# A change to a kernel

A Trainium2 kernel in Tile. Each change is traced through the code before it is run; then its result is given, and at the end why.

## The inputs

From the reference program:

~~~python
D_MODEL = 1024
BATCH = 1
SEQ = 256
DEPTH = 2
GRID_W = 64
CTX_LEN = 256
F32 = jnp.float32
N_EVEN = (DEPTH + 1) // 2
N_ODD = DEPTH // 2
A_HEADS = 4
A_DK = 128
A_DV = 128
A_WIDTH = A_HEADS * A_DK
A_CHUNK = 64
A_IN = 5 * A_WIDTH
B_HEADS = 8
B_KV_HEADS = 2
B_HEAD_DIM = 64
B_QW = B_HEADS * B_HEAD_DIM
B_KVW = B_KV_HEADS * B_HEAD_DIM
B_IN = B_QW + 2 * B_KVW
B_WINDOW = 128
B_BLOCK = 128
ROPE_BASE = 10000.0
EVEN_IN = A_IN + B_IN
EVEN_OUT = A_HEADS * A_DV + B_QW
C_GROUP = 16
C_GROUPS = 32
C_WIDTH = C_GROUP * C_GROUPS
C_STATE = 64
R_HEADS = 8
R_HEAD = 64
R_WIDTH = R_HEADS * R_HEAD
R_LORA_W = 64
R_LORA_A = 64
R_LORA_G = 128
R_SPLITS = (R_WIDTH, R_WIDTH, R_WIDTH, R_LORA_W, R_LORA_W, R_LORA_A, R_LORA_A, R_LORA_G)
R_IN = sum(R_SPLITS)
ODD_IN = C_WIDTH + R_IN
ODD_OUT = C_WIDTH + R_WIDTH
D_FF = 2816
N_EXPERTS = 8
TOP_K = 2
E_FF = 2816
DEEPNORM_ALPHA = (2 * DEPTH) ** 0.25
DEEPNORM_BETA = (8 * DEPTH) ** -0.25
LN_EPS = 1e-5
RWKV_GN_EPS = 64e-5
~~~

The reference program's inputs, by name, type and shape:

~~~text
x: float32 [1, 256, 1024]
c: float32 [1, 1024]
ctx: float32 [1, 256, 1024]
c_ctx: float32 [1024]
ada_w: float32 [2, 1024, 6144]
ada_b: float32 [2, 6144]
ln_g: float32 [2, 2, 1024]
ln_b: float32 [2, 2, 1024]
ev_w_in: float32 [1, 1024, 3328]
ev_w_out: float32 [1, 1024, 1024]
hg_lb: float32 [1, 512]
hg_norm_g: float32 [1, 512]
attn_sink: float32 [1, 8]
ffn_w_gate: float32 [1, 1024, 2816]
ffn_w_up: float32 [1, 1024, 2816]
ffn_w_down: float32 [1, 2816, 1024]
od_w_in: float32 [1, 1024, 2432]
od_w_out: float32 [1, 1024, 1024]
s5_lam_re: float32 [1, 2, 32, 64]
s5_lam_im: float32 [1, 2, 32, 64]
s5_log_dt: float32 [1, 2, 32]
s5_b_re: float32 [1, 32, 64, 16]
s5_b_im: float32 [1, 32, 64, 16]
s5_c_re: float32 [1, 32, 16, 64]
s5_c_im: float32 [1, 32, 16, 64]
s5_d: float32 [1, 512]
s5_glu_w: float32 [1, 512, 512]
rwkv_mu: float32 [1, 1920]
rwkv_w0: float32 [1, 2, 512]
rwkv_w2: float32 [1, 2, 64, 512]
rwkv_a0: float32 [1, 2, 512]
rwkv_a2: float32 [1, 2, 64, 512]
rwkv_g2: float32 [1, 128, 512]
rwkv_k_k: float32 [1, 512]
rwkv_k_a: float32 [1, 512]
rwkv_r_k: float32 [1, 8, 64]
rwkv_ln_g: float32 [1, 512]
rwkv_ln_b: float32 [1, 512]
moe_router_w: float32 [1, 1024, 8]
moe_router_b: float32 [1, 8]
moe_w_gate: float32 [1, 8, 1024, 2816]
moe_w_up: float32 [1, 8, 1024, 2816]
moe_w_down: float32 [1, 8, 2816, 1024]
~~~

## The kernel

This version passes the check below. Parts that the changes do not touch are left out, as marked.

~~~python
from contextlib import ExitStack
import numpy as np
import concourse.bass as bass
import concourse.tile as tile
from concourse import mybir
F32 = mybir.dt.float32
F32R = mybir.dt.float32r
I32 = mybir.dt.int32
U32 = mybir.dt.uint32
AF = mybir.ActivationFunctionType
OP = mybir.AluOpType
AX = mybir.AxisListType
PSUM = bass.MemoryType.PSUM
D = 1024
KB = 8
T = 512
FF = 2816
FB = 22
NE = 8
MRAW = 8
# ... lines 21 to 34 left out
def layout(inp):
# ... lines 36 to 46 left out
    for h in range(4):
        for s in (0, 512, 1024):
            order.append(np.arange(s + h * 128, s + h * 128 + 128))
        order.append(np.arange(1536 + h * 128, 1536 + h * 128 + 128))
    for h in range(4):
        order.append(np.arange(2048 + h * 128, 2048 + h * 128 + 128))
    for j in range(4):
        order.append(np.concatenate([np.arange(2560 + j * 64, 2560 + j * 64 + 64),
                                     np.arange(2560 + (4 + j) * 64, 2560 + (4 + j) * 64 + 64)]))
    order.append(np.arange(3072, 3200))
    order.append(np.arange(3200, 3328))
# ... lines 58 to 80 left out
    wg, wu = (f[n][0].reshape(NE, KB, 128, FF) for n in ("moe_w_gate", "moe_w_up"))
    wd = f["moe_w_down"][0].reshape(NE, FB, 128, D)
    up = []
    for c in range(6):
        f0, f1 = c * 512, min(c * 512 + 512, FF)
        for w in (wg, wu):
            ku = 4 if c < 5 else 8
            for k in range(0, KB, ku):
                up.append(w[:, k:k + ku, :, f0:f1].transpose(0, 2, 1, 3).reshape(NE, 128, 2048))
    dn = [wd[:, n:n + 2].transpose(0, 2, 1, 3).reshape(NE, 128, 2048) for n in range(0, FB, 2)]
    a["moe_w"] = np.stack(up + dn, 1)
    a["moe_router_w"] = f["moe_router_w"][0].reshape(KB, 128, NE).transpose(1, 0, 2)
# ... lines 93 to 101 left out
def constants():
# ... lines 103 to 110 left out
    neg[:, 0] = np.where(i[None] <= i[:, None], 0.0, -1e30)
    neg[:, 1] = np.where(i[None] >= i[:, None], 0.0, -1e30)
# ... lines 113 to 120 left out
    inv = (np.float32(10000.0) ** (-np.arange(16, dtype=np.float32) / np.float32(16))).astype(np.float32)
    ang = np.concatenate([(pos // 64).astype(np.float32)[:, None] * inv,
                          (pos % 64).astype(np.float32)[:, None] * inv], -1)
# ... lines 124 to 129 left out
    same = (i[:, None] // 64 == i[None] // 64)
# ... lines 131 to 143 left out
class Build:
# ... lines 145 to 150 left out
        if self.dumps is not None and name in self.a:
            self.nc.sync.dma_start(self.a[name], ap)
    def mm(self, out, lhsT, rhs, start, stop):
        self.nc.tensor.matmul(out, lhsT, rhs, start=start, stop=stop, skip_group_check=True)
# ... lines 155 to 157 left out
    def evac(self, out, in_):
        self.flip ^= 1
        if self.flip:
            self.nc.scalar.copy(out, in_)
        else:
            self.nc.vector.tensor_copy(out, in_)
    def split(self, pool, raw, shape, tag, bufs=None):
# ... lines 165 to 172 left out
            self.last_lo = self.nc.gpsimd.tensor_sub(lo, raw, hi.bitcast(F32)).ins
        return hi, lo
    def rstd(self, pool, var, n, eps, op=OP.add):
        V = self.nc.vector
        t = pool.tile([128, 4, n], F32, name="nwt", tag=f"nwt{n}", bufs=2)
        v, y, w, s = (t[:, i] for i in range(4))
# ... lines 179 to 187 stand in the diff
        raw = self.wraw.tile([128, kb, 128] if kb else [128, 2, 512], F32, name="wraw", tag="wraw")
        self.nc.sync.dma_start(raw, src)
        return raw
    def split_w(self, raw, shape):
        self.wsp.append(self.wsp.pop(0))
        return self.split(self.wsp[-1], raw, shape, "w")
    def gemm(self, out, raw, xh, xl, order=None):
# ... lines 195 to 197 left out
        for n, k in enumerate(order):
# ... lines 199 to 202 left out
    def rows(self, out, raws, act, tiles, first=True, last=True):
        for j, (n, raw) in enumerate(raws):
# ... lines 205 to 211 left out
    def gate_rows(self, pool, m, c, streams=(0, 1), bank=None):
        g = pool.tile([128, len(streams), D], F32, name="gb", tag="gb", bufs=1)
        for i, s in enumerate(streams):
# ... lines 215 to 221 left out
    def add_rows(self, pool, t, h, p, g, alpha=None, bufs=2):
        V = self.nc.vector
        hs = slice(h * 512, h * 512 + 512)
        x, z = self.x[t // 2][:, t % 2, hs], pool.tile([128, 512], F32, name="z", tag="z", bufs=bufs)
        V.tensor_mul(z, p, g[:, hs])
        if alpha is None:
            return V.tensor_add(x, x, z)
        V.scalar_tensor_tensor(x, x, alpha, z, op0=OP.mult, op1=OP.add)
    BANKS = dict(A=2, B=1, C=2, D=3)
# ... lines 231 to 234 left out
    def bank(self, use, name=None):
# ... lines 236 to 238 left out
        return self.ps.tile([128, 512], F32, name=name or use, tag=kind, bufs=self.BANKS[kind])
# ... lines 240 to 243 left out
    def psum_mx(self, name=None):
        return self.bank("mx", name)
    def psum_ax(self, name=None):
        return self.bank("ax", name)
    def run(self):
        tc, nc, a = self.tc, self.nc, self.a
        with ExitStack() as es:
            self.es = es
            self.per = es.enter_context(tc.tile_pool(name="per", bufs=1))
            self.ps = es.enter_context(tc.tile_pool(name="ps", bufs=1, space=PSUM))
# ... lines 254 to 256 left out
            self.wsp = [self.wes.enter_context(tc.tile_pool(name="wsp", bufs=2))]
            self.setup()
            if self.stop == 'rwkv':
                self.open_x()
                self.phase("dense")
                with tc.tile_pool(name="adap", bufs=1) as self.adap:
                    self.ada_bufs = 2
                    for _ in self.early():
# ... lines 265 to 268 left out
                with tc.tile_pool(name="hraw", bufs=1) as hr:
                    hs = self.make_h(self.new_h(), hr, self.x, lambda k, s: m[:, 8 + k, s:s + 1], lambda k, s: m[:, k, s:s + 1])
                self.save_x()
            else:
                hs, e1 = self.layer0()
            self.xes.close()
            self.layer1(hs, e1)
# ... lines 276 to 284 left out
    def setup(self):
        nc, a, per = self.nc, self.a, self.per
# ... lines 287 to 289 left out
        nc.gpsimd.iota(jp, pattern=[[1, 128]], base=0, channel_multiplier=-1)
# ... lines 291 to 309 left out
    def ada(self, l, chunks):
        nc, a = self.nc, self.a
        for n in chunks:
# ... lines 313 to 323 left out
            self.evac(row, p)
# ... lines 325 to 334 left out
    def ada_sums(self, l, chunks, streams):
        nc, a = self.nc, self.a
        ns = len(streams)
        for n in chunks:
            acc = self.adap.tile([128, ns, 512], F32, name="adas", tag="adar" if ns == 1 else "adas", bufs=1)
            for s in range(4):
                raw = self.adap.tile([128, 2, 512], F32, name="adaw", tag="adaw", bufs=self.ada_bufs)
                nc.sync.dma_start(raw, a["ada_w"][l, n, :, s * 2:s * 2 + 2])
                for k in range(2):
                    for i, st in enumerate(streams):
                        col = self.scol[:, s * 2 + k, st:st + 1]
                        if s == 0 and k == 0:
                            nc.scalar.activation(acc[:, i], raw[:, k], AF.Copy, scale=col)
# ... lines 348 to 353 left out
            for i, st in enumerate(streams):
# ... lines 355 to 358 left out
                nc.vector.reduce_sum(t, q.rearrange("p (b k) -> p b k", k=128), axis=AX.X)
# ... lines 360 to 364 left out
    def make_h(self, hs, rawp, tiles, scale, bias, streams=(0, 1), raws=None, bank=None, blocks=range(KB)):
        nc = self.nc
        V = nc.vector
# ... lines 368 to 391 left out
    def layer0(self):
# ... lines 393 to 403 left out
        hs = self.new_h()
# ... lines 405 to 411 left out
        yp = yes.enter_context(tc.tile_pool(name="yp", bufs=1))
# ... lines 413 to 415 left out
        mp = e2.enter_context(tc.tile_pool(name="mp", bufs=4, side="right"))
# ... lines 417 to 429 left out
        def ahead():
# ... lines 431 to 443 left out
        for _ in fill:
# ... lines 445 to 448 left out
        lp = e2.enter_context(tc.tile_pool(name="lnp", bufs=1, side="right"))
# ... lines 450 to 456 left out
        self.wsp.append(e2.enter_context(tc.tile_pool(name="wsq", bufs=2, side="right")))
        fill = self.early()
        hs, norm, tail = self.norm(lp, 0, 0, m, 24)
# ... lines 460 to 490 left out
        two = [up(f, slice(256, 512)) for f in range(2)]
# ... lines 492 to 496 left out
        for n, (f0, f1) in enumerate(parts):
# ... lines 498 to 507 left out
            if n == 3:
                for _ in fill:
                    pass
                hs, norm, tail = self.norm(lp, 0, 1, self.mod[1], 0)
# ... lines 512 to 523 left out
        for _ in tail((2, 3)):
# ... lines 525 to 566 left out
    def gla_head(self, mp, h, block, ahead=None):
        nc = self.nc
        V = nc.vector
# ... lines 570 to 572 left out
        nc.scalar.activation(q, pq, AF.Tanh, scale=0.5)
        V.scalar_tensor_tensor(q, q, 1.0, pq, op0=OP.add, op1=OP.mult)
# ... lines 575 to 630 left out
        S = [{}, {}]
# ... lines 632 to 649 left out
        nc.scalar.activation(gs, p, AF.Tanh, scale=0.5)
        V.scalar_tensor_tensor(gs, gs, 1.0, p, op0=OP.add, op1=OP.mult)
        po = self.psum_mx()
        for c in range(4):
            cs = slice(c * 128, c * 128 + 128)
            todo = [(att[:, cs], v[:, c])]
# ... lines 656 to 666 left out
        rs = self.rstd(mp, ss, 4, 1e-6)
# ... lines 668 to 677 left out
    def attention(self, mp, block):
        nc = self.nc
        V = nc.vector
# ... lines 681 to 703 left out
        h2 = lambda g: slice(g * 64, g * 64 + 64)
        for qt in range(4):
# ... lines 706 to 708 left out
            for j in range(4):
                ps = [self.psum_ax() for _ in range(2)]
# ... lines 711 to 740 left out
                po = self.psum_ax()
# ... lines 742 to 759 left out
    def norm(self, lp, l, i, m, c0, raws=None, rawp=None):
        nc = self.nc
        V = nc.vector
# ... lines 763 to 769 left out
        hs = self.new_h() if raws is None else None
        def norm(s):
            xt = [self.x[s][:, t] for t in range(2)]
            st = lp.tile([128, 2, 2, 6], F32, name="bst", tag="bst", bufs=2)
            mv = lp.tile([128, 2, 2], F32, name="mv", tag="mv", bufs=2)
# ... lines 775 to 779 left out
            rs = self.rstd(lp, mv[:, :, 1], 2, 1e-5)
            nb = lp.tile([128, 2], F32, name="nb", tag="nb", bufs=2)
# ... lines 782 to 785 left out
        def tail(tiles=range(4)):
# ... lines 787 to 796 left out
    def layer1(self, hs, e1):
# ... lines 798 to 801 left out
        yp = yes.enter_context(tc.tile_pool(name="yp1", bufs=1, side="right"))
# ... lines 803 to 832 left out
        before, inv = {}, {}
# ... lines 834 to 875 left out
        for n, _ in enumerate(units):
# ... lines 877 to 883 left out
        for _ in s5:
# ... lines 885 to 897 left out
        self.lnp = em.enter_context(tc.tile_pool(name="lnp1", bufs=1))
        mp = em.enter_context(tc.tile_pool(name="moe", bufs=1))
# ... lines 900 to 908 left out
        self.mraw = em.enter_context(tc.tile_pool(name="mraw", bufs=1, side="right"))
        self.ring = [self.mraw] * MRAW + [self.mx]
        first = [n for c in range(3) for n in [*range(c * 4, c * 4 + 4)] + ([20 + c * 2, 21 + c * 2] if c else [])]
        ahead = [self.moe_load(0, n) for n in first[:MRAW]]
        kp = em.enter_context(tc.tile_pool(name="mk", bufs=1, side="right"))
# ... lines 914 to 926 left out
        V = nc.vector
# ... lines 928 to 968 left out
        for n, _ in enumerate(fill()):
# ... lines 970 to 973 left out
        for _ in ops:
# ... lines 975 to 995 left out
        V = self.nc.vector
# ... lines 997 to 1014 left out
        V = nc.vector
        one = lambda n, shape: sp.tile(shape, F32, name=n, bufs=1)
# ... lines 1017 to 1066 left out
        V.scalar_tensor_tensor(t2, t2, 1.0, r, op0=OP.add, op1=OP.mult)
        poly(t3, t1, (2.443315711809948e-5, -1.388731625493765e-3, 4.166664568298827e-2, -0.5))
        V.tensor_scalar(t3, t3, 1.0, None, op0=OP.add)
        V.tensor_scalar(t1, k, -1.5, 0.25, op0=OP.add, op1=OP.mult)
        V.tensor_scalar(t1, t1, M, None, op0=OP.add)
        V.tensor_scalar(t1, t1, M, None, op0=OP.subtract)
        V.scalar_tensor_tensor(k, t1, -4.0, k, op0=OP.mult, op1=OP.add)
        odd, t5 = x, r
        V.tensor_scalar(odd, k, 1.0, None, op0=OP.is_equal)
        V.tensor_scalar(t5, k, 3.0, None, op0=OP.is_equal)
# ... lines 1077 to 1150 left out
    def s5_ops(self, sp):
        nc, a = self.nc, self.a
        V = nc.vector
# ... lines 1154 to 1161 left out
        for e in range(8):
            to, half = self.s5_dram[e // 2], e % 2
            ps = slice(e * 2, e * 2 + 2)
# ... lines 1165 to 1207 left out
    def s5(self, sp, yp):
        nc, a, tc = self.nc, self.a, self.tc
        V = nc.vector
        m4 = lambda n, shape: sp.tile(shape, F32, name=n, tag="m4", bufs=2)
        gl = []
        for e in range(8):
# ... lines 1214 to 1228 left out
            pv = self.psum_tp().rearrange("p (a d r c) -> p a d r c", a=2, d=2, r=2)
# ... lines 1230 to 1257 left out
            todo = []
# ... lines 1259 to 1306 left out
        V = self.nc.vector
        yh, yl = (y[:, b] for y in self.s_y)
        two = lambda x: x.rearrange("p (a b) -> p a b", b=64)
# ... lines 1310 to 1312 left out
    def rwkv_in(self, e1, rA, rB, block):
        nc, a, tc = self.nc, self.a, self.tc
        V = nc.vector
        rp = e1.enter_context(tc.tile_pool(name="rin", bufs=1))
# ... lines 1317 to 1354 left out
    def rwkv_prep(self, rA, rp, prep):
        nc, a = self.nc, self.a
        V = nc.vector
        one = lambda n, shape, p=rp: p.tile(shape, F32, name=n, bufs=1)
# ... lines 1359 to 1378 left out
        def lora(d, i):
# ... lines 1380 to 1385 left out
            rows = slice(d * 64, d * 64 + 64)
            ps = []
# ... lines 1388 to 1406 left out
        def decays(i):
            out = []
            for d in range(2):
# ... lines 1410 to 1412 left out
                nc.scalar.activation(od(aa, d), ch(pa), AF.Tanh, bias=half[:, 2 + d, i:i + 1], scale=0.5)
# ... lines 1414 to 1416 left out
                nc.scalar.activation(ex, cs, AF.Exp, scale=-0.5 * CW)
                nc.scalar.activation(cs, cs, AF.Exp, scale=0.5 * CW)
                out.append((aa, ex, cs))
            return out
        def keys(i):
            kk, sq = t2("rkk"), t2("rsk", bufs=1)
            nc.scalar.activation(kk, k[:, i], AF.Copy, scale=col[:, 0, i:i + 1])
            nc.scalar.square(sq, kk)
            p = self.psum_mx()
# ... lines 1426 to 1428 left out
            p = self.psum_mx()
# ... lines 1430 to 1433 left out
        def products(i, kk, parts):
            for d, (aa, ex, en) in enumerate(parts):
                X = rp.tile([128, 8, 4, 64], F32, name="rX", tag="rX", bufs=2)
# ... lines 1437 to 1439 left out
                V.tensor_mul(X[:, :, 0], ch(t), ch(en))
                V.scalar_tensor_tensor(X[:, :, 2, 1:], kko[:, :, 1:], -0.5, ch(ex)[:, :, :63], op0=OP.mult, op1=OP.mult)
                V.tensor_scalar(X[:, :, 2, 0:1], kko[:, :, 0:1], -0.5, None, op0=OP.mult)
                pg = self.psum_mx().rearrange("p (c t) -> p c t", t=64)
                for c in range(8):
                    for h in range(2):
                        hr = slice(h * 64, h * 64 + 64)
                        self.mm(pg[hr, c], X[hr, c, 0], X[hr, c, 2], True, True)
                G = t2("rG", [128, 8, 64], 1)
                V.tensor_mul(G, pg, tri[:, 0, None, :].to_broadcast([128, 8, 64]))
                nc.sync.dma_start(self.d_g[d, :, i].rearrange("c p t -> p c t"), G)
                nc.scalar.activation(aa, aa, AF.Identity, scale=ka[:, 0, i:i + 1], bias=ka[:, 1, i:i + 1])
                V.tensor_mul(ch(aa), ch(aa), od(k[:, i], d))
                V.tensor_mul(X[:, :, 1], ch(aa), ch(en))
                nc.scalar.copy(X[:, 4:, 3], od(ex, d)[:, 4:])
                V.tensor_copy(self.r_last[:, d, :, i:i + 1], ch(ex)[:, :, 63:64])
                dx = self.d_x[d][:, :, i].rearrange("c p x -> p c x")
                nc.sync.dma_start(dx[:, :4, :192], X[:, :4, :3].rearrange("p c s t -> p c (s t)"))
                nc.sync.dma_start(dx[:, 4:], X[:, 4:].rearrange("p c s t -> p c (s t)"))
# ... lines 1459 to 1462 left out
        for i in range(4):
            if i < 3:
                parts.append(decays(i + 1))
                prep(6 + i)
                kk.append(keys(i + 1))
            products(i, kk[i], parts[i])
    def rwkv_values(self, rB):
# ... lines 1470 to 1473 left out
        for t in range(4):
# ... lines 1475 to 1477 left out
            for d, x in enumerate((vt, rev)):
                pt = self.psum_mx()
# ... lines 1480 to 1484 left out
    TILES = [[(slice(0, 128), 64, 192)], [(slice(0, 64), 0, 64), (slice(64, 128), 192, 256)]]
    PLACE = {5: (0, slice(0, 64)), 6: (0, slice(64, 128)), 4: (1, slice(0, 64)), 7: (1, slice(64, 128))}
    def rwkv_gates(self, rV, rB):
        nc, a = self.nc, self.a
        V = nc.vector
        k, r, g2, col, bd = self.r_k, self.r_r, self.r_g2, self.rcol, self.bd
# ... lines 1491 to 1497 left out
        for n, pieces in enumerate(self.TILES):
            pg, pb = self.psum_mm(), self.psum_mx()
            f, c = self.r_f[:, n], self.r_c[:, n]
            for rows, t0, t1 in pieces:
                nc.sync.dma_start(c[rows], self.d_v[0][256 + t0:256 + t1])
                self.mm(pg[rows], self.r_tg[:, t0:t1], g2, True, True)
                for i in range(4):
                    self.mm(pb[rows, i * 2:i * 2 + 2], k[:, i, 256 + t0:256 + t1], bd[:, ::64], True, True)
            b = rV.tile([128, 8], F32, name="rbt", tag="rbt", bufs=2)
            nc.scalar.copy(f, pg)
            nc.scalar.copy(b, pb[:, :8])
# ... lines 1509 to 1513 left out
    def rwkv_inverse(self, es):
        nc = self.nc
        V = nc.vector
        rp = es.enter_context(self.tc.tile_pool(name="rinv", bufs=1, side="right"))
# ... lines 1518 to 1524 left out
        W = rp.tile([128, 32, 32], F32, name="rW", tag="rW", bufs=1)
        nc.scalar.copy(W, M[:, 0:32, 32:64].rearrange("p s t -> p t s"))
        nc.gpsimd.dma_start(dw[:, 32:64], W)
        P = rp.tile([128, 512], F32, name="rP", bufs=1)
        for m in (2, 4, 8, 16):
            nb = 32 // m
            step = 2 * m * 65
            def view(s0, t0, ns, nt):
                full = Mf[:, s0 * 64 + t0:]
                ap = full[:, 0:1]
                return bass.AP(tensor=ap.tensor, offset=ap.offset, ap=[ap.ap[0], [step, nb], [64, ns], [1, nt]])
            Pv = P[:, :nb * m * m].rearrange("p (b s t) -> p b s t", s=m, t=m)
            def tmp():
                t = rp.tile([128, 512], F32, name="rt", tag="rt", bufs=3)
                return t[:, :nb * m * m].rearrange("p (b s t) -> p b s t", s=m, t=m)
            bc = lambda ap, s, u: ap.to_broadcast([128, nb, s, u])
# ... lines 1541 to 1555 left out
        W = rp.tile([128, 32, 32], F32, name="rW", tag="rW", bufs=1)
        nc.scalar.copy(W, M[:, 0:32, 0:32].rearrange("p s t -> p t s"))
        nc.scalar.dma_start(dw[:, 0:32], W)
    SEQ = [[0, 1, 2, 3, 4, 5, 6, 7], [3, 2, 1, 0, 7, 6, 5, 4]]
    def unit_tiles(self, pool, apart=False):
        lk = pool.tile([128, 2, 4, 64], F32, name="lk", tag="lk", bufs=3 if apart else 6)
        zh = pool.tile([128, 4, 128], F32, name="zh", tag="zh", bufs=3 if apart else 6)
        return lk, zh
    def unit_before(self, i, d, rp, lk, zh, zp=None):
        nc = self.nc
        V = nc.vector
        tri = self.tri
        h2 = lambda h: slice(h * 64, h * 64 + 64)
        hi = h2(1)
        p128 = lambda n: self.psum_mx(n).rearrange("p (a b) -> p a b", a=4)
        ch = self.SEQ[d][i]
        lat = ch >= 4
        X = rp.tile([128, 4, 256], F32, name="uX", tag="uX", bufs=2)
        n = 256 if lat else 192
        nc.sync.dma_start(X[:, :, :n], self.d_x[d][ch][:, :, :n])
        if i:
            for h in range(2):
                nc.sync.dma_start(lk[h2(h), h], self.d_x[d][ch][h2(h), :, 128:192])
        bc = lambda ap: ap[:, None, :].to_broadcast([ap.shape[0], 4, 64])
        z = R = None
        if lat:
            t0 = (ch - 4) * 64
            r = self.r_r[:, :, t0:t0 + 64]
            R = zp.tile([128, 4, 64], F32, name="uRr", tag="uRr", bufs=6)
# ... lines 1585 to 1594 stand in the diff
            pg = p128(f"gram{d}{i}")[:, :, :64]
            for p in range(4):
                for h in range(2):
                    self.mm(pg[h2(1 - h), p], X[h2(h), p, 64:128], X[h2(h), p, 128:192], True, True)
            for h in range(2):
                V.tensor_mul(lk[h2(1 - h), h], pg[h2(1 - h)], bc(tri[h2(1 - h), 0]))
        if i < 7:
# ... lines 1602 to 1605 left out
            pt = p128(f"ztr{d}{i}")
            for p in range(4):
                self.mm(pt[:, p], X[:, p, 0:128], dl[:, p], True, True)
            nc.scalar.copy(zh, pt)
        return lk, z, zh, R
    def unit_inverse(self, rp, i, d):
        nc = self.nc
        ch = self.SEQ[d][i]
        Y = rp.tile([128, 4, 64], F32, name="uY", tag="uY", bufs=4)
        W = rp.tile([128, 4, 32], F32, name="uW", tag="uW", bufs=2)
        nc.scalar.dma_start(W, self.d_w[d, ch].rearrange("i p t -> p i t"))
# ... lines 1617 to 1632 stand in the diff
        V = nc.vector
        O = self.r_O = rp.tile([128, 2, 512], F32, name="rO", bufs=1)
        h2 = lambda h: slice(h * 64, h * 64 + 64)
        lo, hi = h2(0), h2(1)
        p64 = lambda n: self.psum_mm(n)[:, :256].rearrange("p (a b) -> p a b", b=64)
        heads = [(p, h) for p in range(4) for h in range(2)]
        new_state = lambda: rp.tile([128, 2, 4, 64], F32, name="uT", tag="uT", bufs=6)
        state = [new_state() for _ in range(2)]
        todo = [(i, d) for i in range(8) for d in range(2)]
        before = dict(done)
        def ahead(n0, n1):
# ... lines 1644 to 1662 stand in the diff
            vus, Rs, Ss = [], [], list(state)
            for d in range(2):
                ch, S = self.SEQ[d][i], state[d]
                vu = rp.tile([128, 4, 2, 64], F32, name="vu", tag="vu", bufs=4)
                dv = self.d_v[d][ch * 64:ch * 64 + 64].rearrange("t (p h v) -> t p h v", p=4, h=2)
                nc.sync.dma_start(vu[hi], dv)
                for h in range(2):
                    nc.sync.dma_start(S[h2(1 - h), h], dv[:, :, h])
                vus.append(vu)
            for d in range(2):
                lk, S = before[i, d][0], state[d]
                pq = p64(f"pq{d}{i}")
                for p, h in heads:
                    r = slice(0, 128) if i else h2(1 - h)
                    self.mm(pq[h2(h), p], lk[r, h, p], S[r, h, p], True, True)
                R = rp.tile([128, 4, 64], F32, name="uR", tag="uR", bufs=2)
                nc.scalar.copy(R, pq)
# ... lines 1680 to 1688 stand in the diff
                    zh, S, dec = before[i, d][2], state[d], self.r_last[:, d, self.SEQ[d][i]]
                    ph = p64(f"ph{d}{i}")
                    N = new_state()
                    t = None
                    if i:
# ... lines 1694 to 1702 stand in the diff
                            (V.tensor_copy if h else nc.scalar.copy)(N[h2(h), h], ph[h2(h)])
                    state[d] = N
                for d in range(2):
                    inv[i + 1, d] = self.unit_inverse(rp, i + 1, d)
            if left:
                outputs(*left)
            left = (i, Ss, vus) if lat else None
            if i < 3:
                ahead(2 * i + 6, 2 * i + 8)
            if i in (4, 5):
                ahead(2 * i + 4, 2 * i + 6)
            yield
        outputs(*left)
    def rwkv_finish(self, rp, yp, n):
        nc = self.nc
        V = nc.vector
        o = self.r_O[:, n].rearrange("p (h v) -> p h v", v=64)
        st = rp.tile([128, 8, 6], F32, name="ost", tag="ost", bufs=1)
        mv = rp.tile([128, 8, 2], F32, name="omv", tag="omv", bufs=1)
        for h in range(8):
            V.bn_stats(st[:, h], o[:, h])
            V.bn_aggr(mv[:, h], st[:, h])
        b8 = lambda x: x[:, :, None].to_broadcast([128, 8, 64])
        nc.gpsimd.tensor_sub(o, o, b8(mv[:, :, 0]))
        nc.gpsimd.tensor_mul(self.r_O[:, n], self.r_O[:, n], self.r_f[:, n])
        rs = self.rstd(rp, mv[:, :, 1], 8, 64e-5)
        V.tensor_mul(o, o, b8(rs))
        o = self.r_O[:, n]
        V.tensor_add(o, o, self.r_c[:, n])
        pt = self.psum_mx()
# ... lines 1733 to 1738 left out
    def route_consts(self, mp, op, m):
        nc, a = self.nc, self.a
        V = nc.vector
        one = lambda n, shape, dt=F32: mp.tile(shape, dt, name=n, bufs=1)
        self.rw = op.tile([128, KB, NE], F32, name="rw")
        nc.gpsimd.dma_start(self.rw, a["moe_router_w"])
        self.rb = op.tile([128, NE], F32, name="rbias")
        nc.gpsimd.dma_start(self.rb, a["moe_router_b"].to_broadcast([128, NE]))
        self.io8 = op.tile([128, NE], F32, name="io8")
        nc.gpsimd.iota(self.io8, pattern=[[1, NE]], base=0, channel_multiplier=0, allow_small_or_imprecise_dtypes=True)
        self.slots = one("slots", [128, 2, 128])
        nc.gpsimd.iota(self.slots, pattern=[[1, 256]], base=1000, channel_multiplier=0, allow_small_or_imprecise_dtypes=True)
        self.gate, self.place = (one(n, [128, 2, NE]) for n in ("gate", "place"))
        self.count = one("count", [1, 2, NE], I32)
# ... lines 1753 to 1757 left out
    def moe_route(self, mp, op, kp, m, out):
        nc, a = self.nc, self.a
        V = nc.vector
        before = kp.tile([128, 128], F32, name="before")
        nc.gpsimd.dma_start(before, a["c_before"])
        one = kp.tile([128, 1], F32, name="one")
        nc.gpsimd.memset(one, 1.0)
        on = one.to_broadcast([128, 128])
        sel = op.tile([128, 2, NE], F32, name="sel")
        w = op.tile([128, 2, 4, NE], F32, name="rtmp")
        ix = op.tile([128, 2, NE], U32, name="rix")
        raws = []
        next(out)
        def norm(t):
            x = self.x[1][:, t]
            st = op.tile([128, 2, 6], F32, name="st", tag="st", bufs=2)
            mv = op.tile([128, 2], F32, name="mv", tag="mv", bufs=2)
            for h in range(2):
                V.bn_stats(st[:, h], x[:, h * 512:h * 512 + 512])
            V.bn_aggr(mv, st)
            rs = self.rstd(op, mv[:, 1:2], 1, 1e-5)
            nb = op.tile([128, 1], F32, name="nb", tag="nb", bufs=2)
            V.scalar_tensor_tensor(nb, mv[:, 0:1], -1.0, rs, op0=OP.mult, op1=OP.mult)
            nc.scalar.activation(x[:, 512:], x[:, 512:], AF.Identity, bias=nb, scale=rs)
            V.tensor_scalar(x[:, :512], x[:, :512], mv[:, 0:1], rs, op0=OP.subtract, op1=OP.mult)
            raw = op.tile([128, KB, 128], F32, name="hraw", tag="wo", bufs=3)
            for h in range(2):
# ... lines 1785 to 1788 left out
                for k in range(4):
                    kk = h * 4 + k
                    ks = slice(k * 128, k * 128 + 128)
                    if h:
                        nc.scalar.activation(raw[:, kk], p[:, ks], AF.Identity, scale=self.sc[:, 0, kk:kk + 1], bias=self.sc[:, 1, kk:kk + 1])
                    else:
                        V.tensor_scalar(raw[:, kk], p[:, ks], self.sc[:, 0, kk:kk + 1], self.sc[:, 1, kk:kk + 1], op0=OP.mult, op1=OP.add)
            raws.append(raw)
        def router(t):
            raw = raws[t]
            pl = self.psum_ax()
            for k in range(KB):
                self.mm(pl[:, :NE], raw[:, k], self.rw[:, k], k == 0, k == KB - 1)
            lg, top, s0, s1 = (w[:, t, i] for i in range(4))
            V.tensor_add(lg, pl[:, :NE], self.rb)
# ... lines 1804 to 1810 left out
            if t:
                self.mm(pr[:, 0:NE], on, sel[:, 0], True, False)
            self.mm(pr[:, 0:NE], before, sel[:, t], t == 0, True)
            pl = self.place[:, t]
            V.scalar_tensor_tensor(pl, pr[:, 0:NE], 1000.0, sel[:, t], op0=OP.add, op1=OP.mult)
        def by_rows(t):
            raw = raws[t]
            th, tl = (kp.tile([128, D], F32R, name=f"ht{n}{t}") for n in "hl")
            for h in range(2):
                hs = slice(h * 512, h * 512 + 512)
# ... lines 1821 to 1823 left out
                nc.scalar.copy(th[:, hs], p)
                V.tensor_sub(tl[:, hs], p, th[:, hs].bitcast(F32))
# ... lines 1826 to 1832 left out
        def later():
            for t in range(2):
                lg, top, s0, s1 = (w[:, t, i] for i in range(4))
                V.tensor_scalar(top[:, 2:4], top[:, 0:2], top[:, 0:1], None, op0=OP.subtract)
# ... lines 1837 to 1842 left out
            pr = self.psum_mm()
            for n in range(2):
                self.mm(pr[:, 0:NE], on, sel[:, n], n == 0, n == 1)
            cf = op.tile([1, 2, NE], F32, name="countf")
            V.tensor_copy(cf[:, 0], pr[0:1, 0:NE])
# ... lines 1848 to 1853 stand in the diff
        self.nc.gpsimd.dma_start(gb.rearrange("p a d -> p (a d)"), self.a["ln_gb"][:, n * 2 * D:(n + 1) * 2 * D].to_broadcast([128, 2 * D]))
        return gb
    def factors(self, gb, c):
        nc = self.nc
        with self.tc.issue_after(self.last_lo):
# ... lines 1859 to 1864 left out
    def gate2(self, mp, m):
        nc = self.nc
        self.g2 = mp.tile([128, D], F32, name="g2")
        for h in range(2):
            pt = self.psum_tp()
            for k in range(4):
# ... lines 1871 to 1877 stand in the diff
        for t in range(2):
            V.tensor_scalar(dr[:, t], self.slots[:, base // 128], self.place[:, t, e:e + 1], None, op0=OP.is_equal)
        if base:
            rows = self.mraw.tile([128, 2048], F32, name="mraw", tag="mraw", bufs=MRAW)
        else:
            rows = mp.tile([128, D], F32, name="gr", tag="gr", bufs=1)
        for h in range(2):
            hs = slice(h * 512, h * 512 + 512)
            pt = self.psum_tp()
            for n in range(4):
                self.mm(pt, dr[:, n // 2], self.hk[n // 2][n % 2][:, hs], n == 0, n == 3)
            self.evac(rows[:, hs], pt)
        hg = [self.yp.tile([128, KB, 128], F32R, name=f"hg{n}", tag=f"y{n}", bufs=2) for n in "hl"]
        for h in range(2):
            pt = self.psum_tp()
            for k in range(4):
                self.tr(pt[:, k * 128:k * 128 + 128], rows[:, (h * 4 + k) * 128:(h * 4 + k) * 128 + 128])
            hh, hl = (x[:, h * 4:h * 4 + 4].rearrange("p a b -> p (a b)") for x in hg)
            nc.scalar.copy(hh, pt)
            V.tensor_sub(hl, pt, hh.bitcast(F32))
# ... lines 1898 to 1904 stand in the diff
        pool = self.mww.pop(0)
        self.mww.append(pool)
        return self.split(pool, raw, [128, 1024], "mw", self.mww.count(pool))
    def moe_load(self, e, n):
        pool = self.ring.pop(0)
        self.ring.append(pool)
# ... lines 1911 to 1917 stand in the diff
        todo = todo or {}
        def unit(n):
            raw = ahead.pop(0) if ahead else self.moe_load(e, n)
            if e == 0 and n == 3:
                self.lo_every = 1 << 30
            halves = []
            for h in range(2):
                halves.append(self.split_m(raw[:, h * 1024:h * 1024 + 1024]))
            return [[x[n_] for x in halves] for n_ in range(2)]
        def proj(n, width):
            p = self.psum_mm()
            ku = 2048 // width
            for i in range(KB // ku):
                wh, wl = unit(n + i)
                for part, w in ((0, wh), (1, wh), (0, wl)):
                    for k in range(ku):
                        kk = i * ku + k
                        hf, ws = divmod(k * width, 1024)
                        self.mm(p[:, :width], hg[part][:, kk], w[hf][:, ws:ws + width], kk == 0 and part == 0 and w is wh,
                                kk == KB - 1 and w is wl)
            return p
        dn = [self.psum_mx() for _ in range(2)]
        def down(c, parts):
            last = c == 5
            for i in range(1 if last else 2):
                wh, wl = unit(22 + c * 2 + i)
                for hs in ((0,), (1,)) if last else ((0, 1),):
                    for part, w in ((0, wh), (1, wh), (0, wl)):
                        for j in range(2):
                            fb = i * 2 + j
                            for h in hs:
                                self.mm(dn[h], parts[part][:, fb], w[j][:, h * 512:h * 512 + 512],
                                        c == 0 and fb == 0 and part == 0 and w is wh, last and fb == 1 and w is wl)
        before = None
        for c in range(6):
            width = 512 if c < 5 else 256
            n = c * 4
            pg = proj(n, width)
            if c == 0 and between:
                between()
            pu = proj(n + (2 if c < 5 else 1), width)
            x = mp.tile([128, 512], F32, name="ma", tag="ma", bufs=2)
            nc.scalar.activation(x[:, :width], pg[:, :width], AF.Silu)
# ... lines 1961 to 1964 left out
            ahw, alw = (mp.tile([128, 512], F32R, name=f"ma{n_}", tag=f"ma{n_}", bufs=3) for n_ in "hl")
# ... lines 1966 to 1968 left out
            if c in todo:
                todo[c]()
            if before is not None:
                down(*before)
            before = (c, (ah, al))
        down(*before)
        ys = []
# ... lines 1976 to 1983 stand in the diff
        def put(then=None):
# ... lines 1985 to 1992 stand in the diff
                    then(t)
        return scale, put
    def moe(self, tc, m, ahead, nxt):
        nc, a = self.nc, self.a
        V = nc.vector
        self.lo_every = 1
        scale = put = None
        self.gate2(self.mw, m)
        for e in range(NE):
            todo, cur = {}, nxt
            if e == 0:
                gb = self.norm_factors(2)
                todo.update({2: lambda: self.factors(gb, 0), 4: lambda: self.factors(gb, 512)})
            if e:
                todo[0] = put
# ... lines 2008 to 2023 stand in the diff
                    for f in self.expert(e, *self.expert_gather(e, 128)):
                        f()
            o = room()
            for t in range(2):
                self.norm_out(t, gb, o)
    def norm_out(self, t, gb, o):
        nc = self.nc
        V = nc.vector
        x, o, g, b = self.x[1][:, t], o[:, t], gb[:, 0], gb[:, 1]
        st = self.lnp.tile([128, 2, 6], F32, name="bst2", tag="bst2", bufs=2)
        mv = self.lnp.tile([128, 2], F32, name="mv2", tag="mv2", bufs=2)
        for h in range(2):
# ... lines 2036 to 2056 stand in the diff
           'rwkv_a0', 'rwkv_a2', 'rwkv_g2', 'rwkv_k_k', 'rwkv_k_a', 'rwkv_r_k', 'rwkv_ln_g', 'rwkv_ln_b',
           'moe_router_w', 'moe_router_b', 'moe_w_gate', 'moe_w_up', 'moe_w_down']
def kernel(**inputs):
    import concourse.bacc as bacc
    from concourse.bass_utils import run_bass_kernel_spmd
    nc = bacc.Bacc("TRN2", target_bir_lowering=False, num_devices=1)
# ... lines 2063 to 2071 left out
~~~

## The check

Each version is built for the chip and then run in the instruction-level simulator with its race detector on. The run must end, and the outputs must be finite and agree with the reference within bounds. A version can fail by a data race, a semaphore race, a deadlock, NaN or inf, wrong values, a read of memory that it has not written, or a refusal by the build. The simulator fills memory that was never written with NaN and refuses most reads of bytes that still belong to an earlier tile. Tile gives a tile its slot at its first write; tiles of one tag take their slots in the order in which the code first writes them, while other ready work may be reordered; a deadlock over slots is found when the kernel is built. The race detector takes semaphore waits and drains, with what follows from them, as order. Queue order serves between TensorE's matmuls and transposes, except in the row-tile case below; on another engine it does not order a compute instruction's write after an earlier compute instruction's read, whatever the distance. It also counts as data races, when nothing orders them, two engines on one PSUM bank and 32-partition quadrant, reads included; two matmuls from different row tiles of one tiling mode into one bank and quadrant; and two Pool instructions in which different Q7 cores both read or both write the same 16 partitions, the cores being counted from each operand's start partition. A wait on an engine's compute instruction covers its earlier compute instructions. Most reads of SBUF or PSUM bytes last written under another tensor's name are refused, padding included.

## Change 1, to the kernel above

~~~diff
--- before.py
+++ after.py
@@ -179,9 +179,14 @@
         V.tensor_scalar(v, var, eps, None, op0=op)
         V.tensor_scalar(s.bitcast(I32), v.bitcast(I32), 1, None, op0=OP.logical_shift_right)
         V.tensor_scalar(y.bitcast(I32), s.bitcast(I32), -1.0, 1597463007.0, op0=OP.mult, op1=OP.add)
+        if n == 1:
+            V.tensor_scalar(v, v, -0.5, None, op0=OP.mult)
         for _ in range(3):
-            V.tensor_mul(w, y, y)
-            V.scalar_tensor_tensor(w, w, -0.5, v, op0=OP.mult, op1=OP.mult)
+            if n == 1:
+                V.tensor_scalar(w, y, y, v, op0=OP.mult, op1=OP.mult)
+            else:
+                V.tensor_mul(w, y, y)
+                V.scalar_tensor_tensor(w, w, -0.5, v, op0=OP.mult, op1=OP.mult)
             V.scalar_tensor_tensor(y, w, 1.5, y, op0=OP.add, op1=OP.mult)
         return y
     def load_w(self, src, kb):
@@ -1585,10 +1590,11 @@
             nc.gpsimd.tensor_mul(R, X[:, :, 192:256], r)
             nc.gpsimd.tensor_copy(X[:, :, 192:256], R)
             z = zp.tile([128, 4, 2, 64], F32, name="uz", tag="uz", bufs=6)
-            for h in range(2):
-                pg = p128(f"gram{d}{i}")
-                for p in range(4):
-                    self.mm(pg[:, p], X[h2(h), p, 0:128], X[h2(h), p, 128:256], True, True)
+            pgs = [p128(f"gram{d}{i}") for _ in range(2)]
+            for p in range(4):
+                for h in range(2):
+                    self.mm(pgs[h][:, p], X[h2(h), p, 0:128], X[h2(h), p, 128:256], True, True)
+            for h, pg in enumerate(pgs):
                 V.tensor_mul(lk[h2(1 - h), h], pg[hi, :, 0:64], bc(tri[hi, 0]))
                 V.tensor_mul(z[:, :, h], pg[:, :, 64:128], bc(tri[:, 1 + d]))
         else:
@@ -1617,16 +1623,17 @@
         nc.scalar.dma_start(Y, self.d_y[d, ch].rearrange("i p t -> p i t"))
         pi = self.psum_mx(f"pi{d}{i}")[:, :256].rearrange("p (n a b) -> p n a b", n=2, a=4)
         pb = rp.tile([128, 4, 32], F32, name="uP", tag="uP", bufs=2)
+        r, o = ([slice(h * 64 + s, h * 64 + s + 32) for h in range(2)] for s in (32, 0))
+        for p in range(4):
+            for h in range(2):
+                self.mm(pi[o[h], 0, p], W[r[h], p], Y[r[h], p, 32:64], True, True)
         for h in range(2):
-            r, o = slice(h * 64 + 32, h * 64 + 64), slice(h * 64, h * 64 + 32)
-            for p in range(4):
-                self.mm(pi[o, 0, p], W[r, p], Y[r, p, 32:64], True, True)
-            self.evac(pb[o], pi[o, 0])
+            self.evac(pb[o[h]], pi[o[h], 0])
+        for p in range(4):
+            for h in range(2):
+                self.mm(pi[o[h], 1, p], W[o[h], p], pb[o[h], p], True, True)
         for h in range(2):
-            o = slice(h * 64, h * 64 + 32)
-            for p in range(4):
-                self.mm(pi[o, 1, p], W[o, p], pb[o, p], True, True)
-            self.evac(Y[o, :, 32:64], pi[o, 1])
+            self.evac(Y[o[h], :, 32:64], pi[o[h], 1])
         return Y
     def rwkv_units(self, ra, rp, done, inv, room):
         nc = self.nc
@@ -1644,19 +1651,20 @@
             for n in range(n0, n1):
                 before[todo[n]] = self.unit_before(*todo[n], ra, *room(n), rp)
         def outputs(i, Ss, vus):
-            for d in range(2):
-                n, rows = self.PLACE[self.SEQ[d][i]]
-                z, X, S, vu = before[i, d][1], before[i, d][3], Ss[d], vus[d]
-                for h in range(2):
-                    po = self.psum_mx(f"po{d}{i}")[:, :256].rearrange("p (a b) -> p a b", b=64)
-                    for p in range(4):
-                        self.mm(po[rows, p], z[:, p, h], vu[:, p, h], True, False)
-                        self.mm(po[rows, p], X[h2(h), p], S[h2(h), h, p], False, True)
-                    o = O[rows, n].rearrange("p (a h v) -> p a h v", a=4, h=2)[:, :, h]
-                    if (d == 0) == (self.SEQ[d][i] < 6):
-                        nc.scalar.copy(o, po[rows])
-                    else:
-                        V.tensor_add(o, o, po[rows])
+            po = self.psum_mx(f"po{i}")
+            pv = po.rearrange("p (a h v) -> p a h v", a=4, h=2)
+            where = [self.PLACE[self.SEQ[d][i]] for d in range(2)]
+            n = where[0][0]
+            assert where[1][0] == n
+            for k in range(2):
+                for p, h in heads:
+                    for d, (_, rows) in enumerate(where):
+                        l, r = ((before[i, d][1][:, p, h], vus[d][:, p, h]), (before[i, d][3][h2(h), p], Ss[d][h2(h), h, p]))[k]
+                        self.mm(pv[rows, p, h], l, r, k == 0 and p == 0 and h == 0, k == 1)
+            if i < 6:
+                nc.scalar.copy(O[:, n], po)
+            else:
+                V.tensor_add(O[:, n], O[:, n], po)
         left = None
         for i in range(8):
             last, lat = i == 7, i >= 4
@@ -1680,9 +1688,9 @@
                 Rs.append(R)
             for d in range(2):
                 pz = p64(f"pz{d}{i}")
+                for p, h in heads:
+                    self.mm(pz[h2(h), p], inv[i, d][h2(h), p], Rs[d][h2(h), p], True, True)
                 for h in range(2):
-                    for p in range(4):
-                        self.mm(pz[h2(h), p], inv[i, d][h2(h), p], Rs[d][h2(h), p], True, True)
                     (V.tensor_copy if h else nc.scalar.copy)(vus[d][lo, :, h], pz[h2(h)])
             if not last:
                 for d in range(2):
@@ -1694,9 +1702,9 @@
                         t = rp.tile([128, 4, 64], F32, name="ulT", tag="ulT", bufs=2)
                         for h in range(2):
                             nc.gpsimd.tensor_mul(t[h2(h)], S[h2(h), h], dec[h2(h), :, None].to_broadcast([64, 4, 64]))
+                    for p, h in heads:
+                        self.mm(ph[h2(h), p], zh[:, p, h2(h)], vus[d][:, p, h], True, True)
                     for h in range(2):
-                        for p in range(4):
-                            self.mm(ph[h2(h), p], zh[:, p, h2(h)], vus[d][:, p, h], True, True)
                         if i:
                             V.tensor_add(N[h2(h), h], t[h2(h)], ph[h2(h)])
                         else:
@@ -1848,6 +1856,8 @@
             V.tensor_reduce(cf[:, 1, 0:1], cf[:, 0], axis=AX.X, op=OP.max)
             V.tensor_copy(self.count[:, 0], cf[:, 0])
             V.tensor_copy(self.count[:, 1, 0:1], cf[:, 1, 0:1])
+            self.most = nc.values_load(self.count[0:1, 1, 0:1], min_val=0, max_val=256,
+                                       skip_runtime_bounds_check_because="a count of 256 tokens")
         return later
     def norm_factors(self, n):
         gb = self.mw.tile([128, 2, D], F32, name="gb", tag="gb", bufs=1)
@@ -1871,7 +1881,7 @@
                 c = m[:, 40 + h * 4 + k, 1:2]
                 self.tr(pt[:, k * 128:k * 128 + 128], c.to_broadcast([128, 128]))
             nc.scalar.copy(self.g2[:, h * 512:h * 512 + 512], pt)
-    def expert_gather(self, e, base):
+    def expert_gather(self, e, base, exact=False):
         nc, mp = self.nc, self.gp
         V = nc.vector
         dr = mp.tile([128, 2, 128], F32R, name="dr", tag="dr", bufs=1)
@@ -1898,7 +1908,7 @@
         pt = self.psum_tp()
         for t in range(2):
             self.tr(pt[:, t * 128:t * 128 + 128], dr[:, t].bitcast(F32))
-        back = mp.tile([128, 256], F32R, name="back", tag="back", bufs=2)
+        back = mp.tile([128, 256], F32 if exact else F32R, name="back", tag="back", bufs=2)
         nc.scalar.copy(back, pt[:, :256])
         return hg, back
     def split_m(self, raw):
@@ -1911,7 +1921,7 @@
         raw = pool.tile([128, 2048], F32, name="mraw", tag="mraw", bufs=self.ring.count(pool))
         self.nc.sync.dma_start(raw, self.a["moe_w"][e, n])
         return raw
-    def expert(self, e, hg, back, ahead=(), todo=None, between=None):
+    def expert(self, e, hg, back, ahead=(), todo=None, between=None, exact=False):
         nc, mp = self.nc, self.mw
         V = nc.vector
         ahead = list(ahead)
@@ -1976,8 +1986,11 @@
         def scale():
             for h in range(2):
                 y = mp.tile([128, 512], F32, name="my", tag="ma", bufs=2)
+                V.tensor_mul(y, dn[h], self.g2[:, h * 512:h * 512 + 512])
+                if exact:
+                    ys.append((y,))
+                    continue
                 yh, yl = (mp.tile([128, 512], F32R, name=f"my{n_}", tag=f"ma{n_}", bufs=3) for n_ in "hl")
-                V.tensor_mul(y, dn[h], self.g2[:, h * 512:h * 512 + 512])
                 nc.scalar.copy(yh, y)
                 V.tensor_sub(yl, y, yh.bitcast(F32))
                 ys.append((yh, yl))
@@ -1985,8 +1998,8 @@
             for t in range(2):
                 for h in range(2):
                     ps = self.psum_tp()
-                    for n_ in range(2):
-                        self.mm(ps, back[:, t * 128:t * 128 + 128], ys[h][n_], n_ == 0, n_ == 1)
+                    for n_, y in enumerate(ys[h]):
+                        self.mm(ps, back[:, t * 128:t * 128 + 128], y, n_ == 0, n_ == len(ys[h]) - 1)
                     o = self.x[1][:, t, h * 512:h * 512 + 512]
                     V.scalar_tensor_tensor(o, ps, self.gate[:, t, e:e + 1], o, op0=OP.mult, op1=OP.add)
                 if then is not None:
@@ -2008,16 +2021,15 @@
             if e + 1 < NE:
                 def gather(e=e):
                     nonlocal nxt
-                    nxt = self.expert_gather(e + 1, 0)
+                    nxt = self.expert_gather(e + 1, 0, e + 2 == NE)
                 todo[3] = gather
-            scale, put = self.expert(e, *cur, ahead if e == 0 else (), todo, scale)
+            scale, put = self.expert(e, *cur, ahead if e == 0 else (), todo, scale, e + 1 == NE)
         gb = self.norm_factors(3)
         room = lambda: self.mx.tile([128, 2, D], F32, name="o", tag="mraw", bufs=1)
         o = room()
         scale()
         put(lambda t: self.norm_out(t, gb, o))
-        most = nc.values_load(self.count[0:1, 1, 0:1], min_val=0, max_val=256, skip_runtime_bounds_check_because="a count of 256 tokens")
-        with tc.If(most > 128):
+        with tc.If(self.most > 128):
             for e in range(NE):
                 n = nc.values_load(self.count[0:1, 0, e:e + 1], min_val=0, max_val=256, skip_runtime_bounds_check_because="a count of 256 tokens")
                 with tc.If(n > 128):
@@ -2036,21 +2048,16 @@
             V.bn_stats(st[:, h], x[:, h * 512:h * 512 + 512])
         V.bn_aggr(mv, st)
         rs = self.rstd(self.lnp, mv[:, 1:2], 1, 1e-5)
-        if t == 0:
-            nb = self.lnp.tile([128, 1], F32, name="nb2")
-            V.scalar_tensor_tensor(nb, mv[:, 0:1], -1.0, rs, op0=OP.mult, op1=OP.mult)
+        to = self.a["out"].rearrange("(a b) d -> a b d", b=64)
         for h in range(2):
             hs = slice(h * 512, h * 512 + 512)
-            if t == 0 and h == 0:
-                nc.scalar.activation(o[:, hs], x[:, hs], AF.Identity, bias=nb, scale=rs)
-                nc.gpsimd.tensor_mul(o[:, hs], o[:, hs], g[:, hs])
-                nc.gpsimd.tensor_add(o[:, hs], o[:, hs], b[:, hs])
+            V.scalar_tensor_tensor(o[:, hs], x[:, hs], mv[:, 0:1], g[:, hs], op0=OP.subtract, op1=OP.mult)
+            V.scalar_tensor_tensor(o[:, hs], o[:, hs], rs, b[:, hs], op0=OP.mult, op1=OP.add)
+            if t == 0:
+                nc.sync.dma_start(self.a["out"][64:192, hs], o[:, hs])
             else:
-                V.scalar_tensor_tensor(o[:, hs], x[:, hs], mv[:, 0:1], g[:, hs], op0=OP.subtract, op1=OP.mult)
-                V.scalar_tensor_tensor(o[:, hs], o[:, hs], rs, b[:, hs], op0=OP.mult, op1=OP.add)
-            to = self.a["out"][:, hs]
-            to = to.rearrange("(a b) d -> a b d", b=64)[::3] if t else to[64:192]
-            (nc.sync if h else nc.scalar).dma_start(to, o[:, hs])
+                nc.sync.dma_start(to[0, :, hs], o[0:64, hs])
+                nc.scalar.dma_start(to[3, :, hs], o[64:128, hs])
 _INPUTS = ['x', 'c', 'ctx', 'c_ctx', 'ada_w', 'ada_b', 'ln_g', 'ln_b', 'ev_w_in', 'ev_w_out', 'hg_lb', 'hg_norm_g',
            'attn_sink', 'ffn_w_gate', 'ffn_w_up', 'ffn_w_down', 'od_w_in', 'od_w_out', 's5_lam_re', 's5_lam_im',
            's5_log_dt', 's5_b_re', 's5_b_im', 's5_c_re', 's5_c_im', 's5_d', 's5_glu_w', 'rwkv_mu', 'rwkv_w0', 'rwkv_w2',
~~~

### Trace

1. Hunks in order.
- `rstd`: for `n == 1`, `v` is scaled by -0.5 once and `w` comes from one `tensor_scalar` with pointer scalars `y`, `v`.
- `unit_before`: two `mx` banks `pgs` live at once, matmuls interleaved over `h`.
- `unit_inverse`: matmuls into `pi` interleaved over `h`, evacuations after.
- `outputs`: one `mx` bank `po` of [128, 512] per step, for both directions and both `h`; one copy or add into `O[:, n]`.
- `pz`, `ph`: matmuls ordered by `heads`, copies after.
- `later`: `values_load` moves here as `self.most`.
- `expert_gather`, `expert`, `scale`, `put`, `moe`: `exact` for expert 7, `back` in F32, `y` (tag `ma`, bufs 2) kept unsplit.
- `norm_out`: VectorE only; output DMAs re-split.

2. `rstd`. `s` and `y` are formed from `v` before `V.tensor_scalar(v, v, -0.5, ...)`, so the seed is unchanged. Then `w = y*y*(-0.5 v)`, the old value. With `n == 1` both scalars are [128, 1] F32 in SBUF from partition 0: same dtype, same quadrant. This closes.

3. `unit_before`. `pgs[0]` takes operands at partitions 0:64, `pgs[1]` at 64:128. The row tiles differ but each has its own tile, hence its own bank. Do two slots exist? `BANKS` gives kinds 2, 1, 2, 3 slots; the mapping of `mx` to a kind is left out. `dn = [self.psum_mx() for _ in range(2)]` holds two at once, but `phase` may remap, so the point stays open for this phase.

4. `unit_inverse`. First group: h=0 reads rows 32:64 and writes partitions 0:32; h=1 reads rows 96:128 and writes 64:96. Second group: h=0 rows 0:32 to partitions 0:32; h=1 rows 64:96 to 64:96. Neighbouring matmuls differ in row tile and also in quadrant. Within quadrant 0 the row tile changes from 32 to 0 between groups. The second group reads `pb[o[h]]`, whose `evac` waits for the first group, so a semaphore lies between them. All matmuls are `True, True`; clearing bits leaves data. No conflict here.

5. `pz`. h=0: rows 0:64, output quadrants 0 and 1; h=1: rows 64:128, output quadrants 2 and 3. Disjoint. `ph` contracts over all 128 partitions (`zh[:, p, h2(h)]`), so there is no row tiling. The copies by ScalarE (h=0) and VectorE (h=1) read different quadrants. Both hunks are pure reorders.

6. `outputs`, placement. i=4: chunks 4 and 7, `PLACE` (1, 0:64) and (1, 64:128). i=5: chunks 5 and 6, n=0, rows 0:64 and 64:128. i=6: chunks 6 and 5, n=0, rows 64:128 and 0:64. i=7: chunks 7 and 4, n=1. The assert holds on every trip. i=4, 5 copy the whole `O[:, 1]`, `O[:, 0]`; i=6, 7 add onto them. The old test `(d == 0) == (SEQ < 6)` copied for (4,0), (4,1), (5,0), (5,1) and added for the rest, which agrees. The column layout `p (a h v)` is the one `o` used.

7. `outputs`, flags. k=0, p=0, h=0: d=0 starts on its two quadrants, d=1 starts on the other two. The Trainium skill, "PSUM — Partial Sum Buffer", states that a start clears the bits of the bank on the written quadrants only, and that later groups on disjoint columns then overwrite. The other seven (p, h) of k=0 write columns (p*2+h)*64 onward with clear bits and overwrite; k=1 adds. All 128 × 512 elements are written before `nc.scalar.copy(O[:, n], po)`. The values are right.

8. `outputs`, row tiles. For k=1 the operands are `before[i, d][3][h2(h), p]` and `Ss[d][h2(h), h, p]`: 64 rows starting at partition 0 for h=0 and 64 for h=1, with 64 output partitions. `heads` runs (0,0), (0,1), (1,0), ..., (3,1). For i=4 the issue order is:
- (p0, h0, d0): row tile 0, partitions 0:64, columns 0:64;
- (p0, h0, d1): row tile 0, partitions 64:128;
- (p0, h1, d0): row tile 64, partitions 0:64, columns 64:128;
- (p0, h1, d1): row tile 64, partitions 64:128, columns 64:128;
- last, (p3, h0, d0) columns 384:448 and (p3, h1, d0) columns 448:512, again both on partitions 0:64.
The first and third are 64×64 tiles of one tiling mode, from different row tiles, into one bank and quadrants 0 and 1. Does anything order them? They have only queue order: the columns are disjoint, no read of `po` lies between them, and a wait on an input of the third covers its producer, not the first matmul's completion. The same skill text states that different row tiles cannot access one bank at the same time, that software must synchronize them, and that disjoint addresses do not help. Before the change `po = self.psum_mx(...)` stood inside `for h in range(2)`, giving each row tile its own tile; that separation is removed. The check counts this pair as a data race, first on the call `outputs(4, ...)` made in trip i=5.

9. `self.most`. `self.count[:, 1, 0:1]` is written by the line just above the load. The call site of `later` is left out; it must precede the `tc.If`, which reads `count` in either version. The register lives longer, and nothing printed shows a shortage.

10. `exact`. `e + 2 == NE` at e=6 gathers for expert 7, and `e + 1 == NE` marks the same expert, so `back` and `y` are both F32 in `self.mm(ps, back[...], y, True, True)`; `len(ys[h]) - 1` is 0. Tag `ma` has 2 slots: `y` for h=0 and h=1 take both and are held until `put`. The earlier `x` tiles of c=4, 5 are consumed ahead of `down`, which `dn` depends on. `put` needs a `tp` bank, not an `ma` slot, and the next `ma` user is inside the `tc.If`. No slot cycle forms. `back` is 1 KiB per partition in both dtypes.

11. `norm_out`. `(x - mean) * g * rs + b` equals the removed form. Rows: t=0 writes 64:192; t=1 writes `to[0]` (0:64) from `o[0:64]` and `to[3]` (192:256) from `o[64:128]`, as `[::3]` did. The ranges are disjoint and cover 256 rows. The repeat inside the `tc.If` rewrites the same DRAM ranges under Tile's tracking.

12. Weighing. Step 8 gives an unordered pair of matmuls on every schedule, reached in the RWKV phase ahead of all MoE changes. A build-time slot deadlock from step 3 would come earlier but rests on an unseen line. The forecast is a data race: a PSUM bank and quadrant conflict across row tiles in `outputs`.

Verdict before the run: it fails with a data race (chance of passing: 7 in 100).

### Result

The version failed with a data race.

~~~text
PsumBankConflict: PSUM bank conflict (core 0): PE WRITE(po4_11142) and the earlier PE WRITE(po4_11142) both use PSUM bank 5, partitions 0-31, and nothing orders them: the earlier instruction is PE instruction #5185 and engine PE is only synchronized with PE instructions through #5143. PSUM collision: two Tensor Engine matmuls from different row tiles (stationary operands at SBUF partitions 0 and 64, tiling mode 64x64) write the same PSUM bank quadrant (partitions 0-63 and 0-63) without ordering. The PE array runs different row tiles of one tiling mode concurrently; on trn2 this is NRT error 1004 (PSUM_COLLISION) at 4 or more fp32 columns per matmul and silently wrong sums at 1-2 columns.
Prior Instruction I-11159 :  PE Matmult out=[dt.float32@po4_11142_set:[[512, 64], [1, 64]]] in=[dt.float32@uT_10563_set:[[512, 64], [1, 64]], dt.float32@uRr_10088_set:[[256, 64], [1, 64]]] start_tensor_calc=False stop_tensor_calc=True tile_size=(64, 64) tile_position=(0, 0) 
Current Instruction I-11161 :  PE Matmult out=[dt.float32@po4_11142_set+64:[[512, 64], [1, 64]]] in=[dt.float32@uT_10563_set+33024:[[512, 64], [1, 64]], dt.float32@uRr_10088_set+16384:[[256, 64], [1, 64]]] start_tensor_calc=False stop_tensor_calc=True tile_size=(64, 64) tile_position=(64, 0) 
~~~

## Trying a fix

Step 8 found this fault. `po4_11142` is the bank of `outputs(4, ...)`; I-11159 (row tile 0) and I-11161 (row tile 64, column offset 64) are its k=1 matmuls for h=0 and h=1. The repair gives each `h` its own bank and keeps the interleaving.

~~~diff
--- before.py
+++ after.py
@@ -1652,6 +1652,5 @@
                 before[todo[n]] = self.unit_before(*todo[n], ra, *room(n), rp)
         def outputs(i, Ss, vus):
-            po = self.psum_mx(f"po{i}")
-            pv = po.rearrange("p (a h v) -> p a h v", a=4, h=2)
+            pos = [self.psum_mx(f"po{i}")[:, :256].rearrange("p (a b) -> p a b", b=64) for _ in range(2)]
             where = [self.PLACE[self.SEQ[d][i]] for d in range(2)]
             n = where[0][0]
@@ -1661,9 +1660,11 @@
                     for d, (_, rows) in enumerate(where):
                         l, r = ((before[i, d][1][:, p, h], vus[d][:, p, h]), (before[i, d][3][h2(h), p], Ss[d][h2(h), h, p]))[k]
-                        self.mm(pv[rows, p, h], l, r, k == 0 and p == 0 and h == 0, k == 1)
-            if i < 6:
-                nc.scalar.copy(O[:, n], po)
-            else:
-                V.tensor_add(O[:, n], O[:, n], po)
+                        self.mm(pos[h][rows, p], l, r, k == 0 and p == 0, k == 1)
+            for h, po in enumerate(pos):
+                o = O[:, n].rearrange("p (a h v) -> p a h v", a=4, h=2)[:, :, h]
+                if i < 6:
+                    nc.scalar.copy(o, po)
+                else:
+                    V.tensor_add(o, o, po)
         left = None
         for i in range(8):
~~~

Each bank now receives 64-row matmuls from one row tile only, and `p == 0` at k=0 starts both directions in each bank. The two copies or adds fill the same columns of `O`. Two `mx` tiles are live together; `pgs` already needs that within `rwkv_units`, and that version built, so a slot deadlock is unlikely. The main remaining risk is a second fault in the later hunks (`self.most`, `exact`, `norm_out`), which the race may have hidden. Chance of passing: 84 in 100.

The patched version passed the check.

The run confirms step 8's cause, and the patch cures the fault: the two row tiles now write separate banks, so their matmuls need no order between them. It gives up the single `po` bank and the single copy or add per step; the order of the matmuls stays. The pass covers the hunks only together: none was tested alone, and the patched version was not run on a chip.

## Why change 1 failed

The rule is in the message and in the Trainium skill, "PSUM — Partial Sum Buffer", which agree: different row tiles of one tiling mode must not access one bank and quadrant together, and software must keep them apart. A run on a chip would go wrong too (not run): at 4 or more fp32 columns, here 64, the skill gives error 1004.

The trace in hindsight. Step 8 decided it: it named the pair that the message reports. Step 3 rested on the left-out mapping of `mx` to a bank kind, step 9 on the left-out call site of `later`. The first result already settles step 3: a deadlock over slots is found when the kernel is built, and that version was built and ran. The patched version holds two `mx` banks in `outputs` as well. It keeps `self.most` and the `exact` path, and the simulator's run met no fault in either; whether that run entered the `tc.If` is not shown. The trace named no second fault, and none showed.

To carry over. When a change packs several matmul outputs into one PSUM tile, list for each matmul its operands' start partition and row count and its output partitions: matmuls of one tiling mode from different row tiles (here 64-row operands at partitions 0 and 64) into the same bank and quadrant need separate PSUM tiles, or a wait or an explicit drain between them, and disjoint columns do not help.
